# A change to a kernel

A Trainium2 kernel in raw Bass. Each change is traced through the code before it is run; then its result is given, and at the end why.

## The inputs

From the reference program:

~~~python
D_MODEL = 1024
BATCH = 1
SEQ = 512
DEPTH = 2
DEC_BATCH = 8
DEC_SEQ = 8
PAST_LEN = 2048
PAGE_SIZE = 128
N_EVEN = (DEPTH + 1) // 2
N_ODD = DEPTH // 2
HEAD_DIM = 64
H_DIFF = D_MODEL // 256
DV_DIFF = 2 * HEAD_DIM
H_DIL = D_MODEL // 128
ROT_DIM = HEAD_DIM // 4
ROPE_THETA = 500000.0
DIL_PATTERNS = ((128, 1), (512, 4), (2048, 16))
WIN_MAX = 2048
CONV_K = 31
D_CONV = D_MODEL
N_GROUPS = 4
E_PER_GROUP = 8
N_EXPERTS = N_GROUPS * E_PER_GROUP
TOP_K_INNER = 2
D_EXPERT = D_MODEL // 2
Q_BLOCK = 128
MOE_BLOCK = 128
EPS = 1e-6
NEG = -1e30
D_QK_DIFF = H_DIFF * HEAD_DIM
D_V_DIFF = H_DIFF * DV_DIFF
D_DIL = H_DIL * HEAD_DIM
D_PROJ = 4 * D_QK_DIFF + D_V_DIFF + 3 * D_DIL
D_MIX = D_V_DIFF + D_DIL
kernel_name = "hybrid_diffattn_dilated_conformer_hmoe_step"
~~~

The reference program's inputs, by name, type and shape:

~~~text
x_prompt: float32 [1, 512, 1024]
x_sample: float32 [8, 8, 1024]
cache_k_diff: float32 [1, 160, 128, 4, 128]
cache_v_diff: float32 [1, 160, 128, 4, 128]
cache_win_k: float32 [1, 8, 2048, 8, 64]
cache_win_v: float32 [1, 8, 2048, 8, 64]
state_conv: float32 [1, 8, 30, 1024]
page_table: int32 [8, 16]
norm_mix: float32 [2, 1024]
norm_ffn: float32 [2, 1024]
norm_final: float32 [1024]
w_in_attn: float32 [1, 1024, 3072]
lambda_q1: float32 [1, 64]
lambda_k1: float32 [1, 64]
lambda_q2: float32 [1, 64]
lambda_k2: float32 [1, 64]
subln_gain: float32 [1, 128]
w_out_attn: float32 [1, 1024, 1024]
w_pw1: float32 [1, 1024, 2048]
b_pw1: float32 [1, 2048]
w_dw: float32 [1, 31, 1024]
b_dw: float32 [1, 1024]
ln_conv_gain: float32 [1, 1024]
ln_conv_bias: float32 [1, 1024]
w_pw2: float32 [1, 1024, 1024]
b_pw2: float32 [1, 1024]
w_router_group: float32 [2, 1024, 4]
w_router_expert: float32 [2, 4, 1024, 8]
w_exp_gate: float32 [2, 32, 1024, 512]
w_exp_up: float32 [2, 32, 1024, 512]
w_exp_down: float32 [2, 32, 512, 1024]
~~~

## The kernel

This version passes the check below. Parts that the changes do not touch are left out, as marked.

~~~python
import math
from contextlib import ExitStack
import numpy as np
import concourse.bass as bass
from concourse import mybir
P = 128
D = 1024
KC = D // P
TP, TS = 512, 64
T = TP + TS
NT = 5
NB, NQ = 8, 8
PAST, PAGE = 2048, 128
NPG = PAST // PAGE
HD = 64
HA = 4
NEG = -1e30
EPS = 1e-6
SCALE = HD ** -0.5
LAM_INIT = 0.8 - 0.6 * math.exp(-0.3 * 0)
PATTERNS = ((128, 1), (512, 4), (2048, 16))
NE, F = 32, 512
HB = 64
NX = 20
NPB, NXP = NE // 2, NX // 2
CK = 31
NWIN = 1280
UE = CK - 1 + TP + NB * (CK - 1 + NQ)
FAR = 4.0e6
HALF = T // 2
def rows(t):
    return P if t < 4 else TS
def log_count(dist):
    dist = np.asarray(dist)
    n = sum(((dist >= 0) & (dist % d == 0) & (dist <= w)).astype(np.float32) for w, d in PATTERNS)
    return np.where(n > 0, np.log(np.maximum(n, 1)), NEG).astype(np.float32)
# ... lines 37 to 87 left out
PARAMS = [("gain", 32), ("subln", 1), ("w_dw", KC * CK), ("b_dw", KC), ("ln_g", KC), ("ln_b", KC),
          ("b_pw1", 16), ("router", 2 * KC * 36), ("lambdas", 4)]
def build(nc, x_prompt, x_sample, ck, cv, wk, wv, st_rows, st_cols, ptab, w_in, w_out, w_pw1, w_pw2,
# ... lines 91 to 93 left out
    ALU, ACT, AX = mybir.AluOpType, mybir.ActivationFunctionType, mybir.AxisListType
    ctx = ExitStack()
    def sb(name, shape, dt=f32):
        return ctx.enter_context(nc.sbuf_tensor(name, shape, dt))
    def sem(name):
        return ctx.enter_context(nc.semaphore(name))
    def scratch(name, shape):
        return nc.dram_tensor(name, shape, f32).ap()
# ... lines 102 to 106 left out
    act_t = sb("act_t", [P, KC, T])
# ... lines 108 to 119 left out
    st = sb("st", [P, 112])
    sti = sb("sti", [P, NB * NPG], i32)
    pt_sb = sti[0:1, :]
    def C(name):
        a, w = ccol[name]
        return cst[:, a:a + w]
    def PR(name):
        a, w = pcol[name]
        return par[:, a:a + w]
    xt = x[:, :].rearrange("p (t d) -> p t d", t=NT)
    ident, ones = C("ident"), C("ones")
    gain = PR("gain").rearrange("p (u k) -> p u k", u=4)
    router = PR("router").rearrange("p (l k e) -> p l k e", l=2, k=KC)
    rope = C("rope").rearrange("p (t s d) -> p t s d", t=NT, s=2)
    codes = C("codes").rearrange("p (s t c) -> p s t c", s=2, t=NT)
    def B(a, n, *shape):
        v = big[:, a:a + n]
        if len(shape) == 2:
            v = v.rearrange("p (a b) -> p a b", a=shape[0])
        elif len(shape) == 3:
            v = v.rearrange("p (a b c) -> p a b c", a=shape[0], b=shape[1])
        return v
    def X(a, n, *shape):
        v = x[:, a:a + n]
        if len(shape) == 2:
            v = v.rearrange("p (a b) -> p a b", a=shape[0])
        elif len(shape) == 3:
            v = v.rearrange("p (a b c) -> p a b c", a=shape[0], b=shape[1])
        return v
    qT = [B(0, 2048, 4, 512), B(6144, 2048, 4, 512)]
    kT = [B(2048, 2048, 4, 512), B(8192, 2048, 4, 512)]
    vP = [B(4096, 2048, 4, 512), B(10240, 2048, 4, 512)]
    qS = [B(12288, 576, 9, 4, 16), B(12800, 576, 9, 4, 16)]
    kS = [B(13312, 256, 4, 64), B(13568, 256, 4, 64)]
    vS = [B(13824, 512), B(14336, 512)]
    zrow = X(0, 2048, 4, 512)
    PTsb = X(0, 2048, 2, 2, 512)
    Ex = X(2048, 2048, 2, 2, 512)
    orow = X(4096, 256, 2, 128)
    rtmp = X(4352, 256, 4, 8, 8)
    S_d, S_w = B(0, 2112), B(2112, 1344)
    KTs = B(3456, 4096, 8, 512)
    PT_d, PT_w = B(7552, 2176, 17, 128), B(9728, 1408, 11, 128)
    aux = X(0, 2048, 4, 512)
    O_all = [X(2048, 1024, 8, 128), X(3072, 1024, 8, 128)]
    Qcur = X(4096, 256, 2, 4, 32)
    comb, csq = B(0, 1024, 8, 128), B(1024, 1024, 8, 128)
    xn = B(11776, 2048, 2, D)
    Xg, XgT = B(0, 2048, 2, D), B(2048, 2048, 2, KC, P)
    sg, hb, hbT = B(4096, 512), B(4608, 512), B(5120, 512, 4, P)
    Y = B(5632, 2048, 2, D)
    y01 = B(7680, 4096, 2, 2, D)
    u_ext = B(0, KC * UE, KC, UE)
    cc = B(KC * UE, KC * T, KC, T)
    sig = B(11376, 2 * T, 2, T)
    mr = B(12528, 2 * T, 2, T)
    brow = big[0:1, 13680:13680 + D]
    crow_p, crow_s = B(12528, D)[0:CK - 1], B(12528 + D, D)[0:TS]
    osq = X(4608, 128)
    gf = B(0, D)
    ps = ctx.enter_context(nc.psum_tensor("ps", [P, 8, 512], f32))
    waited = sem("waited")
    stage = {n: sem(f"stage_{n}") for n in ("pe", "act", "dve", "pool")}
    act_step, dve_step, pool_step = sem("act_step"), sem("dve_step"), sem("pool_step")
    loaded = [sem(f"loaded{s}") for s in range(6)]
    consts_in, table_io = sem("consts_in"), sem("table_io")
    rows_out2 = [sem(f"rows_out_{i}") for i in range(2)]
    out_done, copy_done = sem("out_done"), sem("copy_done")
    norm_sq, norm_rows, norm_tr, norm_ev = sem("norm_sq"), sem("norm_rows"), sem("norm_tr"), sem("norm_ev")
    z_mm, z_copy, z_rope, z_tr, z_tev = sem("z_mm"), sem("z_copy"), sem("z_rope"), sem("z_tr"), sem("z_tev")
    z_out = [sem(f"z_out{i}") for i in range(4)]
    a_s, a_max, a_exp, a_p, a_t, a_ptev = sem("a_s"), sem("a_max"), sem("a_exp"), sem("a_p"), sem("a_t"), sem("a_ptev")
    r_slot = sem("r_slot")
    a_o, a_sq, a_row, a_ot, a_cat = sem("a_o"), sem("a_sq"), sem("a_row"), sem("a_ot"), sem("a_cat")
    q_ready, t_done, te_act, te_dve, s_mm = sem("q_ready"), sem("t_done"), sem("te_act"), sem("te_dve"), sem("s_mm")
    sd_ev, sw_ev, max_ready, exp_done = sem("sd_ev"), sem("sw_ev"), sem("max_ready"), sem("exp_done")
    pt_done, ptev_act, ptev_dve, pv_done, o_ev = sem("pt_done"), sem("ptev_act"), sem("ptev_dve"), sem("pv_done"), sem("o_ev")
    aux_in = [sem("auxk_in"), sem("auxv_in")]
    f_mm, f_ev, x_first, x_in = sem("f_mm"), sem("f_ev"), sem("x_first"), sem("x_in")
    p_mm, p_ev = sem("p_mm"), sem("p_ev")
    r_mm, r_ev, r_exp = sem("r_mm"), sem("r_ev"), sem("r_exp")
    lam_mm, lam_exp, lam_ready, zeroed = sem("lam_mm"), sem("lam_exp"), sem("lam_ready"), sem("zeroed")
    moe = []
    for l in range(2):
        for kind in ("m", "x"):
# ... lines 205 to 216 left out
    class Steps:
        def __init__(self, eng, s):
            self.eng, self.s, self.base, self.k = eng, s, 0, 0
        @property
        def n(self):
            return self.base + self.k
        def start(self, base):
            self.base, self.k = base, 0
        def __call__(self, ins):
            ins.then_inc(self.s, 1)
            self.k += 1
            return ins
        def done(self):
            self.eng.wait_ge(self.s, self.n)
    NAMES = ("pe", "act", "dve", "pool")
    class Fence:
        def __init__(self, eng, name):
            self.eng, self.name, self.n = eng, name, 0
        def __call__(self):
            self.n += 1
            self.eng.drain().then_inc(stage[self.name], 1)
            for o in NAMES:
                self.eng.wait_ge(stage[o], self.n)
# ... lines 240 to 242 left out
    PER_BATCH = [128, 128, 128, 128, 112, 112]
    AFTER_BATCH = [16 + NB * n for n in PER_BATCH]
    def slot(s, a):
        return ring[:, s, :].rearrange("p (a n) -> p a n", a=a)
    def eslots(par):
        return (2, 3, 4) if par == 0 else (5, 0, 1)
    def moe_base(l, s):
        return AFTER_BATCH[s] + (16 if s < 2 else 0) + l * (16 * 16 + 16)
    qtab = {0: 0, 1: 1, 3: 2, 4: 3}
    def stores_before(k):
        return sum(1 for i in range(k % 4, k, 4) if i // NT in (1, 3) and i < 4 * NT)
    GROUPS = [None, (0, 0, 4, 0), (0, 4, 4, 512), (1, 0, 4, 1024), (1, 4, 4, 1536),
              (4, 0, 4, 0), (4, 4, 4, 512), (None, 0, 2, 1024)]
    CHUNKS = [(0, range(0, 4)), (0, range(4, 8)), (0, range(8, 12)), (0, range(12, 16)), (0, range(16, 17)),
              (1, range(0, 4)), (1, range(4, 8)), (1, range(8, 11))]
    ITEMS = [(qt, kind, c) for qt in range(4) for c in range(4) for kind in (0, 1)]
    NI = len(ITEMS)
    rcol = {"n": 0}
    def R(*shape):
        n = int(np.prod(shape))
        a = rcol["n"]
        rcol["n"] += n
        return B(a, n, *shape) if len(shape) > 1 else B(a, n)
    L = R(NT, 36)
    g_max, g_sub, g_exp, g_hit, g_top = R(NT), R(NT, 4), R(NT, 4), R(NT, 4), R(NT)
    g_one, g_pen, g_sum, e_all = R(NT, 4), R(NT, 4), R(NT), R(NT, NE)
    m_1, m_2, top, hit = R(NT), R(NT), R(NT), R(NT, NE)
    one = [R(NT, NE), R(NT, NE)]
    e_dif, e_exp, both = R(NT), R(NT), R(NT, NE)
    rank, slot_f, pick = R(NT, NE), R(NT, NE), R(NT, NE)
# ... lines 273 to 277 left out
    NTB = NPB + NXP
    tokI, codeI = sti[:, 0:NTB], sti[:, NTB:2 * NTB]
    tokS, codeS, slotI = sti[:, 52:54], sti[:, 54:56], sti[:, 100:110]
    XE, XN = 56, 56 + NX
    wdw = PR("w_dw").rearrange("p (c j) -> p c j", c=KC)
    us = u_ext[:, :, CK - 1 + TP:].rearrange("p c (b w) -> p c b w", b=NB)
    PE_CH = (KC - 2, KC - 1)
    block = ctx.enter_context(nc.Block())
    @block.sync
    def _(sp):
# ... lines 288 to 333 left out
        def first_free(i):
            if i < 6:
                sp.wait_ge(z_mm, 5 * (i + 1))
            else:
                sp.wait_ge(stage["dve"], 3)
                sp.wait_ge(stage["pe"], 3)
                sp.wait_ge(stage["act"], 3)
                sp.wait_ge(stage["pool"], 3)
        request(0, first_free)
        with sp.Fori(1, NB) as b:
            def later_free(i):
                if i in (0, 1, 4, 6):
                    sp.wait_ge(t_done, (b - 1) * 28 + {0: 8, 1: 16, 4: 24, 6: 28}[i])
                    sp.sem_inc(waited)
                else:
                    sp.wait_ge(pv_done, (b - 1) * 8 + {2: 2, 3: 4, 5: 7, 7: 8}[i] + 1)
                    sp.sem_inc(waited)
            request(b, later_free)
        wo = w_out.rearrange("(k p) (n c) -> n p k c", p=P, n=2)
        for n in range(2):
            sp.wait_ge(t_done, (NB - 1) * 28 + 8 * (n + 1))
            sp.dma_start(slot(n, 8), wo[n]).then_inc(loaded[n], 16)
        def expert_load(l, e, par, kind, done):
            t = eslots(par)[kind]
            src = (w_g, w_u, w_d)[kind][bass.ds(e + NE * l, 1)].rearrange("a r c -> (a r) c")
            src = src.rearrange("(k p) c -> p k c", p=P)
            sp.dma_start(slot(t, 8 if kind < 2 else 4), src).then_inc(loaded[t] if done is None else done, 16)
        def moe_weights(l):
            m, mx = moe[2 * l], moe[2 * l + 1]
# ... lines 363 to 380 left out
            with sp.Fori(1, NPB) as j:
                for kind in range(3):
# ... lines 383 to 388 left out
                    for par_ in range(2):
                        expert_load(l, 2 * j + par_, par_, kind, None)
            sp.wait_ge(r_slot, 2 * l + 2)
            n_pairs = sp.value_load(sti[0:1, XN:XN + 1], min_val=0, max_val=NXP)
            with sp.Fori(0, NXP) as j:
# ... lines 394 to 419 left out
    def _(act):
        A = Steps(act, act_step)
        fence = Fence(act, "act")
        A_ = nc.scalar.activation
        def copy(o, i):
            return A_(o, i, ACT.Copy)
        def norm(u):
            for t in range(NT):
                r = rows(t)
                if t:
                    A.done()
                A(A_(xn[0:r, 0, :], xt[0:r, t, :], ACT.Square, accum_out=st[0:r, t:t + 1]))
            A.done()
            act.drain().then_inc(norm_sq, 1)
        act.wait_ge(lam_mm, 1)
        A_(st[:, 20:22], ps[:, 7, 0:2], ACT.Exp).then_inc(lam_exp, 1)
        act.wait_ge(x_first, 32)
        act.wait_ge(zeroed, 1)
# ... lines 438 to 440 left out
        for n in range(6):
            for t in range(NT):
# ... lines 443 to 457 left out
                else:
                    dst = vP[n // 4][:, t, :] if t < 4 else vS[n // 4][0:r, :]
                    copy(dst, bank).then_inc(z_copy, 1)
        fence()
        for s in range(NI + 3):
            if s < NI:
                qt, kind, c = ITEMS[s]
                n = (qt + 1) * P
                act.wait_ge(a_max, s + 1)
                if s > 1:
# ... lines 468 to 470 left out
                for j in range(2):
                    a = 2 * (s % 2) + j
                    A_(Ex[:, s % 2, j, 0:n], ps[:, a, 0:n], ACT.Exp, bias=st[:, 32 + a:33 + a],
                       scale=(SCALE if kind == 0 else 1.0), accum_out=st[:, 36 + a:37 + a]).then_inc(a_exp, 1)
            m = s - 1
            if 0 <= m < NI:
                qt, kind, c = ITEMS[m]
                n = (qt + 1) * P
                act.wait_ge(a_t, m + 1)
                if m > 1:
                    act.wait_ge(a_o, m - 1)
                if kind == 0:
                    copy(PTsb[:, m % 2, 0, 0:n], ps[:, 4, 0:n]).then_inc(a_ptev, 1)
                else:
                    copy(PTsb[:, m % 2, :, 0:n], ps[:, 4:6, 0:n]).then_inc(a_ptev, 1)
            m = s - 2
            if 0 <= m < NI and ITEMS[m][1] == 0:
                act.wait_ge(a_o, m + 1)
                if m > 0:
                    act.wait_ge(a_row, m)
                if A.k:
                    A.done()
                A(A_(osq, ps[:, 6, 0:P], ACT.Square, accum_out=st[:, 44:45]))
                A.done()
                act.drain().then_inc(a_sq, 1)
        fence()
        fence()
        with act.Fori(0, NB) as b:
            def tev(g):
                nb = GROUPS[g][2]
                for c in (0, 2):
                    act.wait_ge(t_done, b * 28 + 4 * (g - 1) + c + 1)
                    act.wait_ge(s_mm, (b * 8 + (0 if g <= 2 else g - 1)) + 1)
                    copy(KTs[:, 4 * (g % 2) + c, 0:nb * P], ps[:, 0, 0:nb * P]).then_inc(te_act, 1)
            def sd(g):
                act.wait_ge(s_mm, b * 8 + g + 2)
                act.wait_ge(pv_done, b * 8 + 1)
                copy(S_d[:, (g - 1) * 512:g * 512], ps[:, 2 + g % 2, :]).then_inc(sd_ev, 1)
            tev(1); tev(2); sd(1); tev(3); sd(2); tev(4); sd(3); tev(5); sd(4); tev(6)
            act.wait_ge(max_ready, b * 2 + 1)
            A_(S_d, S_d, ACT.Exp, bias=st[:, 48:49], scale=SCALE, accum_out=st[:, 50:51]).then_inc(exp_done, 1)
            tev(7)
            act.wait_ge(max_ready, b * 2 + 2)
            A_(S_w, S_w, ACT.Exp, bias=st[:, 49:50], scale=1.0, accum_out=st[:, 51:52]).then_inc(exp_done, 1)
            for k in (1, 3, 5):
                w, blocks = CHUNKS[k]
# ... lines 517 to 528 left out
        def silu_step(m, n):
            act.wait_ge(m["g"], n + 2)
            act.wait_ge(m["hb"], n + 1)
            A_(sg, ps[:, 0, :], ACT.Silu).then_inc(m["silu"], 1)
        def hbt_step(m, n):
            act.wait_ge(m["ht"], n + 2)
            act.wait_ge(m["y"], 2 * n + 1)
            copy(hbT, ps[:, 4, :].rearrange("p (k c) -> p k c", k=4)).then_inc(m["hbt"], 1)
        def y_step(m, n, par_, used):
            for h in range(2):
                act.wait_ge(m["y"], 2 * n + h + 2)
                if used is not None and h == 0:
                    act.wait_ge(m[f"scattered{par_}"], used)
                copy(Y[:, par_, h * 512:(h + 1) * 512], ps[:, 5 + h, :]).then_inc(m["yev"], 1)
        def layer_ffn(l):
            norm(1 + 2 * l)
            fence()
            act.wait_ge(r_ev, 3 * l + 1)
            A_(g_exp, g_sub, ACT.Exp).then_inc(r_exp, 1)
            act.wait_ge(r_ev, 3 * l + 2)
            A_(e_exp, e_dif, ACT.Exp).then_inc(r_exp, 1)
            fence()
            m, mx = moe[2 * l], moe[2 * l + 1]
# ... lines 552 to 568 left out
        for ch in range(KC):
# ... lines 570 to 573 left out
            A_(sig[:, ch % 2, :].rearrange("p (h n) -> p h n", h=2), ps[:, bank + 2:bank + 4, 0:HALF],
               ACT.Sigmoid, bias=PR("b_pw1")[:, 8 + ch:9 + ch], scale=1.0).then_inc(pw_sig, 1)
            if ch in (4, 5):
                c = PE_CH[ch - 4]
# ... lines 578 to 583 left out
        def tap_sums(i):
            c = PE_CH[i]
            A_(cc[:, c, 0:TP], ps[:, 2 * i, :], ACT.Identity, bias=PR("b_dw")[:, c:c + 1], scale=1.0)
            A_(cc[:, c, TP:T], ps[:, 2 * i + 1, 0:TS], ACT.Identity, bias=PR("b_dw")[:, c:c + 1], scale=1.0)
# ... lines 588 to 595 left out
        for ch in range(KC):
            if ch > 1:
                act.wait_ge(ln_sums, ch)
            A_(sig[:, ch % 2, :], cc[:, ch, :], ACT.Square).then_inc(ln_squares, 1)
        act.wait_ge(ln_steps, 2)
        A_(mr[:, 1, :], mr[:, 1, :], ACT.Sqrt).then_inc(ln_squares, 1)
        for ch in range(KC):
            act.wait_ge(ln_steps, ch + 3)
# ... lines 604 to 610 left out
    def _(dve):
        V = nc.vector
        S = Steps(dve, dve_step)
        fence = Fence(dve, "dve")
        def link(ins):
            S(ins)
            S.done()
# ... lines 618 to 623 left out
        S.done()
        dve.drain().then_inc(lam_ready, 1)
        dve.wait_ge(lam_exp, 1)
        link(V.tensor_tensor(st[:, 25:26], st[:, 20:21], st[:, 21:22], ALU.subtract))
        link(V.tensor_scalar(st[:, 25:26], st[:, 25:26], LAM_INIT, None, ALU.add))
        link(V.scalar_tensor_tensor(st[:, 24:25], C("coef_lam"), st[:, 25:26], C("coef_one"), ALU.mult, ALU.add))
        link(V.tensor_scalar(st[:, 25:26], st[:, 25:26], -1.0, None, ALU.mult))
        def rstd(o, i, n):
            p, w = o.shape
            v, half, t = (st[0:p, a:a + w] for a in (70, 78, 86))
            link(V.tensor_scalar(v, i, 1.0 / n, EPS, ALU.mult, ALU.add))
            link(V.tensor_scalar(half, v, -0.5, None, ALU.mult))
            link(V.tensor_scalar(t.bitcast(i32), v.bitcast(i32), 1, None, ALU.arith_shift_right))
            link(V.tensor_scalar(o.bitcast(i32), t.bitcast(i32), -1, 0x5f3759df, ALU.mult, ALU.add))
            for _ in range(3):
                link(V.tensor_tensor(t, o, o, ALU.mult))
                link(V.tensor_tensor(t, t, half, ALU.mult))
                link(V.scalar_tensor_tensor(o, t, 1.5, o, ALU.add, ALU.mult))
        def norm(u):
            dve.wait_ge(norm_sq, u + 1)
            rstd(st[:, 5:10], st[:, 0:5], D)
            def turned(t):
                r = rows(t)
                dve.wait_ge(norm_tr, NT * u + t + 1)
                src = ps[:, 2 * (t % 2):2 * (t % 2) + 2, :].rearrange("p a (k c) -> p (a k) c", k=4)
                V.tensor_tensor(act_t[:, :, t * P:t * P + r], src[:, :, 0:r],
                                gain[:, u, :].unsqueeze(2).broadcast_to((P, KC, r)), ALU.mult).then_inc(norm_ev, 1)
            for t in range(NT):
                r = rows(t)
# ... lines 653 to 663 left out
        def z_turned(n, t, k):
            dve.wait_ge(z_tr, k + 1)
            src = ps[:, k % 2, :].rearrange("p (h c) -> p h c", h=4)
            w = n // 3
            if t < 4:
                dst = (kT if n in (1, 4) else qT)[w]
                V.tensor_copy(dst[:, :, t * P:(t + 1) * P], src).then_inc(z_tev, 1)
            elif n in (1, 4):
                V.tensor_copy(kS[w], src[:, :, 0:TS]).then_inc(z_tev, 1)
            else:
                for j in range(2):
                    p = slice(64 * j, 64 * j + 64)
                    for h in range(4):
                        ins = V.tensor_copy(qS[w][p, 0:NB, h, 8 * j:8 * j + 8],
                                            src[p, h, 0:TS].rearrange("p (b q) -> p b q", b=NB))
                        if j == 1 and h == 3:
                            ins.then_inc(z_tev, 1)
        link(V.memset(B(12288, 1024), 0.0))
        prev = None
        i_z = 0
        for n in range(6):
            for t in range(NT):
# ... lines 686 to 693 left out
                x1, x2 = z3[:, :, 0:8], z3[:, :, 8:16]
                cos = rope[0:r, t, 0:1, :].broadcast_to((r, 8, 8))
                sin = rope[0:r, t, 1:2, :].broadcast_to((r, 8, 8))
                S(V.tensor_tensor(rtmp[0:r, 0], x1, cos, ALU.mult))
                S(V.tensor_tensor(rtmp[0:r, 1], x2, sin, ALU.mult))
                S(V.tensor_tensor(rtmp[0:r, 2], x2, cos, ALU.mult))
                S(V.tensor_tensor(rtmp[0:r, 3], x1, sin, ALU.mult))
                S.done()
                S(V.tensor_tensor(x1, rtmp[0:r, 0], rtmp[0:r, 1], ALU.subtract))
                V.tensor_tensor(x2, rtmp[0:r, 2], rtmp[0:r, 3], ALU.add).then_inc(z_rope, 1)
                if prev:
                    z_turned(*prev)
                prev = (n, t, k)
        z_turned(*prev)
        fence()
        for s in range(NI + 3):
            if s < NI:
                qt, kind, c = ITEMS[s]
                n = (qt + 1) * P
                a = 2 * (s % 2)
                dve.wait_ge(a_s, s + 1)
                if 2 * (s - 1) > 0:
                    dve.wait_ge(a_exp, 2 * (s - 1))
                sc = ps[:, a:a + 2, 0:n]
                if kind == 0:
                    diag = ps[:, a:a + 2, n - P:n]
                    link(V.tensor_tensor(diag, diag, C("causal").unsqueeze(1).broadcast_to((P, 2, P)), ALU.add))
                else:
                    msk = C("dilated")[:, (3 - qt) * P:].unsqueeze(1).broadcast_to((P, 2, n))
                    link(V.scalar_tensor_tensor(sc, sc, SCALE, msk, ALU.mult, ALU.add))
                link(V.tensor_reduce(st[:, 32 + a:34 + a], sc, AX.X, ALU.max))
                V.tensor_scalar(st[:, 32 + a:34 + a], st[:, 32 + a:34 + a], -SCALE if kind == 0 else -1.0, None,
                                ALU.mult).then_inc(a_max, 1)
            m = s - 2
            if 0 <= m < NI:
                a = 2 * (m % 2)
                dve.wait_ge(a_o, m + 1)
                if m > 1:
                    dve.wait_ge(a_ot, m - 1)
                if ITEMS[m][1] == 0:
                    dve.wait_ge(a_sq, sum(1 for i in range(m + 1) if ITEMS[i][1] == 0))
                    rstd(st[:, 45:46], st[:, 44:45], P)
                    V.tensor_scalar(orow[:, m % 2, :], ps[:, 6, 0:P], st[:, 45:46], None, ALU.mult).then_inc(a_row, 1)
                else:
                    V.tensor_tensor(orow[:, m % 2, :].rearrange("p (j d) -> p j d", j=2),
                                    ps[:, 6, 0:P].rearrange("p (j d) -> p j d", j=2),
                                    st[:, 40 + a:42 + a].unsqueeze(2).broadcast_to((P, 2, HD)),
                                    ALU.mult).then_inc(a_row, 1)
            m = s - 3
            if 0 <= m < NI:
                qt, kind, c = ITEMS[m]
                dve.wait_ge(a_ot, m + 1)
                dst = act_t[:, 4 * kind + c, qt * P:(qt + 1) * P]
                if kind == 0:
                    V.tensor_scalar(dst, ps[:, 7, 0:P], PR("subln"), 1.0 - LAM_INIT, ALU.mult,
                                    ALU.mult).then_inc(a_cat, 1)
                else:
                    V.tensor_copy(dst, ps[:, 7, 0:P]).then_inc(a_cat, 1)
            if s < NI:
                qt, kind, c = ITEMS[s]
                n = (qt + 1) * P
                a = 2 * (s % 2)
                dve.wait_ge(a_exp, 2 * (s + 1))
                if s > 1:
                    dve.wait_ge(a_row, s - 1)
                rc = st[:, 40 + a:42 + a]
                if kind == 0:
                    link(V.reciprocal(rc, st[:, 36 + a:38 + a]))
                    S(V.tensor_scalar(Ex[:, s % 2, 0, 0:n], Ex[:, s % 2, 0, 0:n], rc[:, 0:1], None, ALU.mult))
                    link(V.tensor_tensor(rc[:, 1:2], rc[:, 1:2], st[:, 25:26], ALU.mult))
                    V.scalar_tensor_tensor(Ex[:, s % 2, 0, 0:n], Ex[:, s % 2, 1, 0:n], rc[:, 1:2],
                                           Ex[:, s % 2, 0, 0:n], ALU.mult, ALU.add).then_inc(a_p, 1)
                else:
                    V.reciprocal(rc, st[:, 36 + a:38 + a]).then_inc(a_p, 1)
        fence()
        S(V.memset(Qcur, 0.0))
        S(V.memset(ps[:, 6:8, 0:P], 0.0))
        S.done()
        for w in range(2):
            ins = V.tensor_copy(Qcur[:, w, :, 0:16], qS[w][:, 0, :, :])
        S(ins)
        S.done()
        dve.drain().then_inc(q_ready, 1)
        fence()
        steps0 = S.n
        PER = 6
        with dve.Fori(0, NB) as b:
            S.start(b * PER + steps0)
            def tev(g):
                nb = GROUPS[g][2]
                for c in (1, 3):
                    dve.wait_ge(t_done, b * 28 + 4 * (g - 1) + c + 1)
                    dve.wait_ge(s_mm, (b * 8 + (0 if g <= 2 else g - 1)) + 1)
                    V.tensor_copy(KTs[:, 4 * (g % 2) + c, 0:nb * P], ps[:, 1, 0:nb * P]).then_inc(te_dve, 1)
            def sw(g):
                dve.wait_ge(s_mm, b * 8 + g + 2)
                dve.wait_ge(pv_done, b * 8 + 1)
                at, n = (g - 5) * 512, GROUPS[g][2] * P
                V.scalar_tensor_tensor(S_w[:, at:at + n], ps[:, 2 + g % 2, 0:n], SCALE,
                                       C("old_win")[:, at:at + n], ALU.mult, ALU.add).then_inc(sw_ev, 1)
# ... lines 794 to 838 left out
        rstd(st[0:32, 54:62], st[0:32, 54:62], P)
        V.tensor_tensor(c32, c32, st[0:32, 54:62].unsqueeze(2).broadcast_to((32, NB, P)), ALU.mult).then_inc(f_ev, 1)
        dve.wait_ge(f_mm, 2)
        new = act_t[:, :, TP:T].rearrange("p k (b q) -> p k b q", b=NB)
# ... lines 843 to 850 left out
        def residual(u):
            for i in range(2 * NT):
                n, t = divmod(i, NT)
                r = rows(t)
                dve.wait_ge(p_mm, u * 2 * NT + i + 1)
                xx = xt[0:r, t, n * 512:(n + 1) * 512]
                V.tensor_tensor(xx, xx, ps[0:r, i % 4, :], ALU.add).then_inc(p_ev, 1)
# ... lines 858 to 860 left out
        def hb_step(m, n):
            dve.wait_ge(m["u"], n + 2)
            dve.wait_ge(m["silu"], n + 2)
            dve.wait_ge(m["ht"], n + 1)
            V.tensor_tensor(hb, sg, ps[:, 1, :], ALU.mult).then_inc(m["hb"], 1)
        def xgt_step(l, m, n, par_, free):
            dve.wait_ge(m["xt"], n + 1)
            if free is not None:
                dve.wait_ge(m["u"], free + 1)
            V.tensor_tensor(XgT[:, par_], ps[:, 2:4, :].rearrange("p a (k c) -> p (a k) c", k=4),
                            gain[:, 1 + 2 * l, :].unsqueeze(2).broadcast_to((P, KC, P)),
                            ALU.mult).then_inc(m["xgt"], 1)
        def layer_ffn(l):
# ... lines 874 to 880 left out
            def wide_(a, n):
                return a.unsqueeze(2).broadcast_to((P, NT, n))
            def first_hit(o, v, m, rank_, n, top_, tmp):
                link(V.tensor_tensor(tmp, v, wide_(m, n), ALU.is_equal))
                link(V.tensor_tensor(tmp, tmp, rank_.unsqueeze(1).broadcast_to((P, NT, n)), ALU.mult))
                link(V.tensor_reduce(top_, tmp, AX.X, ALU.max))
                link(V.tensor_tensor(o, tmp, wide_(top_, n), ALU.is_equal))
# ... lines 888 to 933 left out
            for s in range(2):
                link(V.tensor_tensor(pick, slot_f, one[s], ALU.mult))
                link(V.tensor_reduce(slots[:, s], pick, AX.X, ALU.add))
            V.tensor_copy(slotI, slots.rearrange("p s t -> p (s t)")).then_inc(r_slot, 1)
            r0 = slice(0, 1)
            link(V.tensor_tensor(x_hit[r0], incl[r0].unsqueeze(1).broadcast_to((1, NX, NE)),
# ... lines 940 to 944 left out
            link(V.tensor_reduce(x_exp[r0, 0:1], x_pair[r0], AX.X, ALU.add))
            V.tensor_copy(sti[r0, XN:XN + 1], x_exp[r0, 0:1]).then_inc(r_slot, 1)
            dve.wait_ge(r_mm, 3 * l + 3)
            link(V.tensor_copy(sti[:, 0:2 * NTB], ps[:, 5, 0:2 * NTB]))
# ... lines 949 to 979 left out
        def gate(ch):
            bank = 4 * (ch % 2)
            ba = PR("b_pw1")[:, ch:ch + 1]
            dve.wait_ge(pw_sig, ch + 1)
            S(V.scalar_tensor_tensor(u_ext[:, ch, CK - 1:CK - 1 + HALF], ps[:, bank, 0:HALF], ba,
                                     sig[:, ch % 2, 0:HALF], ALU.add, ALU.mult))
            rest = TP - HALF
            S(V.scalar_tensor_tensor(u_ext[:, ch, CK - 1 + HALF:CK - 1 + TP], ps[:, bank + 1, 0:rest], ba,
                                     sig[:, ch % 2, HALF:TP], ALU.add, ALU.mult))
            V.scalar_tensor_tensor(us[:, ch, :, CK - 1:], ps[:, bank + 1, rest:HALF].rearrange("p (b q) -> p b q", b=NB),
                                   ba, sig[:, ch % 2, TP:T].rearrange("p (b q) -> p b q", b=NB),
                                   ALU.add, ALU.mult).then_inc(glu, 1)
        def taps(ch):
            dve.wait_ge(glu, ch + 1)
            S.done()
            for j in range(CK):
                for o, i in ((cc[:, ch, 0:TP], u_ext[:, ch, j:j + TP]),
                             (cc[:, ch, TP:T].rearrange("p (b q) -> p b q", b=NB), us[:, ch, :, j:j + NQ])):
                    if j == 0:
                        S(V.tensor_scalar(o, i, wdw[:, ch, 0:1], PR("b_dw")[:, ch:ch + 1], ALU.mult, ALU.add))
                    else:
                        dve.wait_ge(dve_step, S.n - 1)
                        S(V.scalar_tensor_tensor(o, i, wdw[:, ch, j:j + 1], o, ALU.mult, ALU.add))
# ... lines 1003 to 1015 left out
        link(V.tensor_scalar(mean.rearrange(halves, h=2), ps[:, 0:2, 0:HALF], 1.0 / D, None, ALU.mult))
        V.tensor_tensor(cc, cc, mean.unsqueeze(1).broadcast_to((P, KC, T)), ALU.subtract).then_inc(ln_steps, 1)
        dve.wait_ge(ln_sums, KC + 1)
        V.tensor_scalar(inv.rearrange(halves, h=2), ps[:, 2:4, 0:HALF], 1.0 / D, EPS, ALU.mult, ALU.add).then_inc(ln_steps, 1)
# ... lines 1020 to 1038 left out
    def _(pe):
        fence = Fence(pe, "pe")
        mm = nc.tensor.matmul
        def turn(o, i, n=P):
            return nc.tensor.transpose(o, i, ident[0:n, 0:n])
        def norm(u):
            for t in range(NT):
                r = rows(t)
                pe.wait_ge(norm_rows, NT * u + t + 1)
                if t >= 2:
                    pe.wait_ge(norm_ev, NT * u + t - 1)
                for k in range(KC):
                    ins = turn(ps[:, 2 * (t % 2) + k // 4, (k % 4) * P:(k % 4) * P + r],
                               xn[0:r, t % 2, k * P:(k + 1) * P], r)
                ins.then_inc(norm_tr, 1)
# ... lines 1054 to 1058 left out
        def z_turn(n, t, k):
            r = rows(t)
            pe.wait_ge(z_rope, k + 1)
            if k > 1:
                pe.wait_ge(z_tev, k - 1)
            for h in range(4):
                ins = turn(ps[:, k % 2, h * P:h * P + r], zrow[0:r, k % 4, h * P:(h + 1) * P], r)
            ins.then_inc(z_tr, 1)
# ... lines 1067 to 1085 left out
        for s in range(NI + 3):
            if s < NI:
# ... lines 1088 to 1091 left out
                for j in range(2):
                    p = slice(64 * j, 64 * j + 64)
                    ins = mm(ps[:, 2 * (s % 2) + j, 0:n], qT[kind][p, c, qt * P:(qt + 1) * P],
                             kT[kind][p, c, 0:n], start=True, stop=True)
                ins.then_inc(a_s, 1)
            m = s - 2
            if 0 <= m < NI:
                qt, kind, c = ITEMS[m]
                pe.wait_ge(a_ptev, m + 1)
                if m > 0:
                    pe.wait_ge(a_row, m)
                nj = 2 if kind else 1
                for j in range(nj):
                    w = P // nj
                    for kb in range(qt + 1):
                        ins = mm(ps[:, 6, j * w:(j + 1) * w], PTsb[:, m % 2, j, kb * P:(kb + 1) * P],
                                 vP[kind][:, kb, c * P + j * w:c * P + (j + 1) * w],
                                 start=(kb == 0), stop=(kb == qt))
                ins.then_inc(a_o, 1)
            m = s - 1
            if 0 <= m < NI:
                qt, kind, c = ITEMS[m]
                pe.wait_ge(a_p, m + 1)
                if m > 0:
                    pe.wait_ge(a_ptev, m)
                for j in range(2 if kind else 1):
                    for kb in range(qt + 1):
                        ins = turn(ps[:, 4 + j, kb * P:(kb + 1) * P], Ex[:, m % 2, j, kb * P:(kb + 1) * P])
                ins.then_inc(a_t, 1)
            m = s - 3
            if 0 <= m < NI:
                pe.wait_ge(a_row, m + 1)
                if m > 0:
                    pe.wait_ge(a_cat, m)
                turn(ps[:, 7, 0:P], orow[:, m % 2, :]).then_inc(a_ot, 1)
        fence()
        fence()
        with pe.Fori(0, NB) as b:
            def turn_keys(g):
                s, first, nb, _ = GROUPS[g]
                if g in (1, 3, 5):
                    pe.wait_ge(loaded[s], b * PER_BATCH[s] + 16 + PER_BATCH[s])
                if g == 7:
                    pe.wait_ge(aux_in[0], b * 16 + 16)
                for c in range(4):
                    u = 4 * (g - 1) + c
                    pe.wait_ge((te_act, te_dve)[c % 2], b * 14 + u // 2 + 1)
                    for i in range(nb):
                        blk = aux[:, i, c * P:(c + 1) * P] if s is None else slot(s, 8)[:, first + i, c * P:(c + 1) * P]
                        ins = turn(ps[:, c % 2, i * P:(i + 1) * P], blk)
                    ins.then_inc(t_done, 1)
            def scores(g):
# ... lines 1144 to 1234 left out
        fence()
        def project(u, src, done):
            for i in range(2 * NT):
                n, t = divmod(i, NT)
                r = rows(t)
                if t == 0:
                    pe.wait_ge(loaded[n], done[n])
                if i >= 4:
                    pe.wait_ge(p_ev, u * 2 * NT + i - 3)
# ... lines 1244 to 1251 left out
        def xt_step(m, n, par_, gathered):
            pe.wait_ge(m[f"gathered{par_}"], gathered)
            pe.wait_ge(m["xgt"], n + 1)
            for k in range(KC):
                ins = turn(ps[:, 2 + k // 4, (k % 4) * P:(k % 4 + 1) * P], Xg[:, par_, k * P:(k + 1) * P])
            ins.then_inc(m["xt"], 1)
        def gu_step(m, n, par_, weights):
            pe.wait_ge(m["xgt"], n + 2)
            for i, (name, used) in enumerate((("g", "silu"), ("u", "hb"))):
                pe.wait_ge(m[used], n + 1)
                weights(i)
                for k in range(KC):
                    for w in range(2):
                        half = slice(w * HB, (w + 1) * HB)
                        ins = mm(ps[half, i, :], XgT[:, par_, k, half], slot(eslots(w)[i], 8)[:, k, :],
                                 start=(k == 0), stop=(k == KC - 1))
                ins.then_inc(m[name], 1)
# ... lines 1269 to 1307 left out
            def weights(turns):
                def w(kind):
                    for par_ in range(2):
                        s = eslots(par_)[kind]
                        pe.wait_ge(loaded[s], turns * 16 + moe_base(l, s))
                return w
# ... lines 1314 to 1331 left out
                        def x_weights(kind):
                            pe.wait_ge(x_loaded[l][kind], j * 64 + (par_ + 1) * 32)
# ... lines 1334 to 1354 left out
        def diagonal_taps(i):
            c = PE_CH[i]
            pe.wait_ge(diagonals, i + 1)
            pe.wait_ge(glu, c + 1)
            for j in range(CK):
                tap = slot(2 + i, 32)[:, j, :]
                mm(ps[:, 2 * i, :], tap, u_ext[:, c, j:j + TP], start=(j == 0), stop=(j == CK - 1))
                ins = mm(ps[:, 2 * i + 1, 0:TS].rearrange("p (b q) -> p b q", b=NB), tap, us[:, c, :, j:j + NQ],
                         start=(j == 0), stop=(j == CK - 1))
            ins.then_inc(pw_mm, 1)
# ... lines 1365 to 1392 left out
    def _(pool):
        G = Steps(pool, pool_step)
        fence = Fence(pool, "pool")
        IDX = bass.IndirectOffsetOnAxis
        def load_x(src_p, src_s):
            pool.dma_start(xt[:, 0:4, :], src_p.rearrange("(t p) d -> p t d", p=P)).then_inc(x_in, 16)
            pool.dma_start(xt[0:TS, 4, :], src_s).then_inc(x_in, 16)
# ... lines 1400 to 1410 left out
        for n in range(6):
            for t in range(NT):
# ... lines 1413 to 1417 left out
                if n in qtab:
                    k = qtab[n] * NT + t
                    pool.wait_ge(z_rope, k + 1)
                    src = zrow[0:rows(t), k % 4, :]
                    pool.dma_start(dst, src).then_inc(z_out[k % 4], 16)
                else:
                    pool.wait_ge(z_copy, n * NT + t + 1)
                    src = vP[n // 4][:, t, :] if t < 4 else vS[n // 4][0:TS, :]
                    pool.dma_start(dst, src).then_inc(out_done, 16)
                    n_v += 1
        for i in range(4):
# ... lines 1429 to 1434 left out
        def layer_ffn(l):
# ... lines 1436 to 1441 left out
            fence()
            pool.wait_ge(r_slot, 2 * l + 1)
            for s in range(2):
                for t in range(NT):
# ... lines 1446 to 1456 left out
            def gather_dma(mm_, par_):
                pool.indirect_dma_start(Xg[:, par_, :], None, h_rows[l], IDX(tokS[:, par_:par_ + 1], 0),
                                        bounds_check=T - 1, oob_is_err=False).then_inc(mm_[f"gathered{par_}"], 16)
            def scatter_dma(mm_, par_):
                pool.indirect_dma_start(y_rows[l], IDX(codeS[:, par_:par_ + 1], 0), Y[:, par_, :], None,
                                        bounds_check=2 * T - 1, oob_is_err=False).then_inc(mm_[f"scattered{par_}"], 16)
            def do_gather(mm_, xt_needed, par_, block_, ready):
                if xt_needed is not None:
                    pool.wait_ge(mm_["xt"], xt_needed)
                    pool.sem_inc(waited)
                pool.tensor_copy(tokS[:, par_:par_ + 1], tokI[:, block_]).then_inc(tok_ready, 1)
                pool.wait_ge(tok_ready, ready)
                pool.sem_inc(waited)
                gather_dma(mm_, par_)
            def do_scatter(mm_, n, par_, block_, used, ready):
                pool.wait_ge(mm_["yev"], 2 * n + 3)
                pool.sem_inc(waited)
                if used is not None:
                    pool.wait_ge(mm_[f"scattered{par_}"], used)
                    pool.sem_inc(waited)
                pool.tensor_copy(codeS[:, par_:par_ + 1], codeI[:, block_]).then_inc(code_ready, 1)
                pool.wait_ge(code_ready, ready)
                pool.sem_inc(waited)
                scatter_dma(mm_, par_)
# ... lines 1481 to 1491 left out
            def extra_gather(i, par_, block_, copies):
                pool.tensor_copy(tokS[:, par_:par_ + 1], sti[:, block_]).then_inc(x_tok[l], 1)
                pool.wait_ge(x_tok[l], copies)
                pool.sem_inc(waited)
                gather_dma(mx, par_)
# ... lines 1497 to 1543 left out
        layer_ffn(1)
        pool.dma_start(gf, vecs[1:2, :].broadcast_to((P, D))).then_inc(x_in, 16)
        for t in range(NT):
            r = rows(t)
            pool.wait_ge(norm_rows, 4 * NT + t + 1)
            dst = y_p[t * P:(t + 1) * P] if t < 4 else y_s
            pool.dma_start(dst, xn[0:r, t % 2, :]).then_inc(rows_out2[t % 2], 16)
        for i in range(2):
            pool.wait_ge(rows_out2[i], 16 * (3 - i) * 3)
    ctx.close()
_OUTS = [(1, 512, 1024), (8, 8, 1024), (1, 1, 512, 4, 128), (1, 1, 512, 4, 128), (1, 8, 8, 4, 128), (1, 8, 8, 4, 128),
         (1, 1, 512, 8, 64), (1, 1, 512, 8, 64), (1, 8, 2048, 8, 64), (1, 8, 2048, 8, 64), (1, 1, 30, 1024), (1, 8, 30, 1024)]
_VIEWS = [(512, 1024), (64, 1024), (512, 512), (512, 512), (64, 512), (64, 512),
          (512, 512), (512, 512), (8, 2048, 512), (8, 2048, 512), (30, 1024), (8, 30, 1024)]
def kernel(**inputs):
# ... lines 1559 to 1563 left out
    def cols(v, n):
        return v.reshape(n, P).T
    def pad(v):
        return _np.concatenate([v.reshape(-1), _np.zeros(P - HD, v.dtype)]).reshape(P, 1)
# ... lines 1568 to 1578 left out
    st = a["state_conv"][0]
# ... lines 1580 to 1590 left out
    for i, v in enumerate(arrays):
        v = _np.ascontiguousarray(v)
        given[f"in_{i}"] = v
        args.append(nc.dram_tensor(f"in_{i}", v.shape, _mybir.dt.from_np(v.dtype), kind="ExternalInput").ap())
    for i, shape in enumerate(_VIEWS):
        args.append(nc.dram_tensor(f"out_{i}", shape, _mybir.dt.float32, kind="ExternalOutput").ap())
# ... lines 1597 to 1600 left out
~~~

## The check

Each version is built for the chip and then run in the instruction-level simulator with its race detector on. The run must end, and the outputs must be finite and agree with the reference within bounds. A version can fail by a data race, a semaphore race, a deadlock, NaN or inf, wrong values, a read of memory that it has not written, or a refusal by the build. The simulator fills memory that was never written with NaN and refuses most reads of bytes that still belong to an earlier tile.

## Change 1, to the kernel above

~~~diff
--- before.py
+++ after.py
@@ -156,6 +156,7 @@
     PTsb = X(0, 2048, 2, 2, 512)
     Ex = X(2048, 2048, 2, 2, 512)
     orow = X(4096, 256, 2, 128)
+    orow4 = X(4352, 512, 4, 128)
     rtmp = X(4352, 256, 4, 8, 8)
     S_d, S_w = B(0, 2112), B(2112, 1344)
     KTs = B(3456, 4096, 8, 512)
@@ -175,7 +176,7 @@
     mr = B(12528, 2 * T, 2, T)
     brow = big[0:1, 13680:13680 + D]
     crow_p, crow_s = B(12528, D)[0:CK - 1], B(12528 + D, D)[0:TS]
-    osq = X(4608, 128)
+    osq = X(4864, 128)
     gf = B(0, D)
     ps = ctx.enter_context(nc.psum_tensor("ps", [P, 8, 512], f32))
     waited = sem("waited")
@@ -189,7 +190,7 @@
     z_mm, z_copy, z_rope, z_tr, z_tev = sem("z_mm"), sem("z_copy"), sem("z_rope"), sem("z_tr"), sem("z_tev")
     z_out = [sem(f"z_out{i}") for i in range(4)]
     a_s, a_max, a_exp, a_p, a_t, a_ptev = sem("a_s"), sem("a_max"), sem("a_exp"), sem("a_p"), sem("a_t"), sem("a_ptev")
-    r_slot = sem("r_slot")
+    r_slot, a_norm = sem("r_slot"), sem("a_norm")
     a_o, a_sq, a_row, a_ot, a_cat = sem("a_o"), sem("a_sq"), sem("a_row"), sem("a_ot"), sem("a_cat")
     q_ready, t_done, te_act, te_dve, s_mm = sem("q_ready"), sem("t_done"), sem("te_act"), sem("te_dve"), sem("s_mm")
     sd_ev, sw_ev, max_ready, exp_done = sem("sd_ev"), sem("sw_ev"), sem("max_ready"), sem("exp_done")
@@ -257,6 +258,8 @@
               (1, range(0, 4)), (1, range(4, 8)), (1, range(8, 11))]
     ITEMS = [(qt, kind, c) for qt in range(4) for c in range(4) for kind in (0, 1)]
     NI = len(ITEMS)
+    def turned_before(m):
+        return sum(1 + (ITEMS[i][2] == 3) for i in range(m) if ITEMS[i][1] == 1)
     rcol = {"n": 0}
     def R(*shape):
         n = int(np.prod(shape))
@@ -485,14 +488,16 @@
                     copy(PTsb[:, m % 2, :, 0:n], ps[:, 4:6, 0:n]).then_inc(a_ptev, 1)
             m = s - 2
             if 0 <= m < NI and ITEMS[m][1] == 0:
-                act.wait_ge(a_o, m + 1)
-                if m > 0:
-                    act.wait_ge(a_row, m)
+                qt, kind, c = ITEMS[m]
+                act.wait_ge(a_row, m + 1)
+                if qt > 0:
+                    act.wait_ge(a_norm, qt)
                 if A.k:
                     A.done()
-                A(A_(osq, ps[:, 6, 0:P], ACT.Square, accum_out=st[:, 44:45]))
-                A.done()
-                act.drain().then_inc(a_sq, 1)
+                A(A_(osq, orow4[:, c, :], ACT.Square, accum_out=st[:, 44 + c:45 + c]))
+                if c == 3:
+                    A.done()
+                    act.drain().then_inc(a_sq, 1)
         fence()
         fence()
         with act.Fori(0, NB) as b:
@@ -706,6 +711,8 @@
                 prev = (n, t, k)
         z_turned(*prev)
         fence()
+        def recip(m):
+            return st[:, 54 + 2 * (m % 3):56 + 2 * (m % 3)]
         for s in range(NI + 3):
             if s < NI:
                 qt, kind, c = ITEMS[s]
@@ -724,39 +731,14 @@
                 link(V.tensor_reduce(st[:, 32 + a:34 + a], sc, AX.X, ALU.max))
                 V.tensor_scalar(st[:, 32 + a:34 + a], st[:, 32 + a:34 + a], -SCALE if kind == 0 else -1.0, None,
                                 ALU.mult).then_inc(a_max, 1)
-            m = s - 2
-            if 0 <= m < NI:
-                a = 2 * (m % 2)
-                dve.wait_ge(a_o, m + 1)
-                if m > 1:
-                    dve.wait_ge(a_ot, m - 1)
-                if ITEMS[m][1] == 0:
-                    dve.wait_ge(a_sq, sum(1 for i in range(m + 1) if ITEMS[i][1] == 0))
-                    rstd(st[:, 45:46], st[:, 44:45], P)
-                    V.tensor_scalar(orow[:, m % 2, :], ps[:, 6, 0:P], st[:, 45:46], None, ALU.mult).then_inc(a_row, 1)
-                else:
-                    V.tensor_tensor(orow[:, m % 2, :].rearrange("p (j d) -> p j d", j=2),
-                                    ps[:, 6, 0:P].rearrange("p (j d) -> p j d", j=2),
-                                    st[:, 40 + a:42 + a].unsqueeze(2).broadcast_to((P, 2, HD)),
-                                    ALU.mult).then_inc(a_row, 1)
-            m = s - 3
-            if 0 <= m < NI:
-                qt, kind, c = ITEMS[m]
-                dve.wait_ge(a_ot, m + 1)
-                dst = act_t[:, 4 * kind + c, qt * P:(qt + 1) * P]
-                if kind == 0:
-                    V.tensor_scalar(dst, ps[:, 7, 0:P], PR("subln"), 1.0 - LAM_INIT, ALU.mult,
-                                    ALU.mult).then_inc(a_cat, 1)
-                else:
-                    V.tensor_copy(dst, ps[:, 7, 0:P]).then_inc(a_cat, 1)
             if s < NI:
                 qt, kind, c = ITEMS[s]
                 n = (qt + 1) * P
                 a = 2 * (s % 2)
                 dve.wait_ge(a_exp, 2 * (s + 1))
-                if s > 1:
-                    dve.wait_ge(a_row, s - 1)
-                rc = st[:, 40 + a:42 + a]
+                if s > 2:
+                    dve.wait_ge(a_row, s - 2)
+                rc = recip(s)
                 if kind == 0:
                     link(V.reciprocal(rc, st[:, 36 + a:38 + a]))
                     S(V.tensor_scalar(Ex[:, s % 2, 0, 0:n], Ex[:, s % 2, 0, 0:n], rc[:, 0:1], None, ALU.mult))
@@ -765,6 +747,37 @@
                                            Ex[:, s % 2, 0, 0:n], ALU.mult, ALU.add).then_inc(a_p, 1)
                 else:
                     V.reciprocal(rc, st[:, 36 + a:38 + a]).then_inc(a_p, 1)
+            m = s - 2
+            if 0 <= m < NI:
+                qt, kind, c = ITEMS[m]
+                dve.wait_ge(a_o, m + 1)
+                if kind == 0:
+                    if qt > 0:
+                        dve.wait_ge(a_ot, turned_before(8 * qt))
+                    V.tensor_copy(orow4[:, c, :], ps[:, 6, 0:P]).then_inc(a_row, 1)
+                else:
+                    if m > 4:
+                        dve.wait_ge(a_ot, turned_before(m - 4) + 1)
+                    V.tensor_tensor(orow[:, c % 2, :].rearrange("p (j d) -> p j d", j=2),
+                                    ps[:, 6, 0:P].rearrange("p (j d) -> p j d", j=2),
+                                    recip(m).unsqueeze(2).broadcast_to((P, 2, HD)), ALU.mult).then_inc(a_row, 1)
+                if (kind, c) == (1, 3):
+                    dve.wait_ge(a_sq, qt + 1)
+                    dve.wait_ge(a_row, m)
+                    rstd(st[:, 60:64], st[:, 44:48], P)
+                    V.tensor_tensor(orow4, orow4, st[:, 60:64].unsqueeze(2).broadcast_to((P, 4, P)),
+                                    ALU.mult).then_inc(a_norm, 1)
+            m = s - 3
+            if 0 <= m < NI and ITEMS[m][1] == 1:
+                qt, kind, c = ITEMS[m]
+                done = turned_before(m)
+                q = slice(qt * P, (qt + 1) * P)
+                dve.wait_ge(a_ot, done + 1)
+                V.tensor_copy(act_t[:, 4 + c, q], ps[:, 7, 0:P]).then_inc(a_cat, 1)
+                if c == 3:
+                    dve.wait_ge(a_ot, done + 2)
+                    V.tensor_scalar(act_t[:, 0:4, q], ps[:, 7, :].rearrange("p (c q) -> p c q", c=4), PR("subln"),
+                                    1.0 - LAM_INIT, ALU.mult, ALU.mult).then_inc(a_cat, 1)
         fence()
         S(V.memset(Qcur, 0.0))
         S(V.memset(ps[:, 6:8, 0:P], 0.0))
@@ -1119,11 +1132,19 @@
                         ins = turn(ps[:, 4 + j, kb * P:(kb + 1) * P], Ex[:, m % 2, j, kb * P:(kb + 1) * P])
                 ins.then_inc(a_t, 1)
             m = s - 3
-            if 0 <= m < NI:
+            if 0 <= m < NI and ITEMS[m][1] == 1:
+                qt, kind, c = ITEMS[m]
+                done = turned_before(m)
                 pe.wait_ge(a_row, m + 1)
-                if m > 0:
-                    pe.wait_ge(a_cat, m)
-                turn(ps[:, 7, 0:P], orow[:, m % 2, :]).then_inc(a_ot, 1)
+                if done:
+                    pe.wait_ge(a_cat, done)
+                turn(ps[:, 7, 0:P], orow[:, c % 2, :]).then_inc(a_ot, 1)
+                if c == 3:
+                    pe.wait_ge(a_norm, qt + 1)
+                    pe.wait_ge(a_cat, done + 1)
+                    for h in range(4):
+                        ins = turn(ps[:, 7, h * P:(h + 1) * P], orow4[:, h, :])
+                    ins.then_inc(a_ot, 1)
         fence()
         fence()
         with pe.Fori(0, NB) as b:
~~~

### Trace

1. The hunks in order.
   - Views: `orow4 = X(4352, 512, 4, 128)` is added, and `osq` moves from X column 4608 to 4864.
   - Semaphores: `a_norm` is added. Helper: `turned_before(m)` is added.
   - ACT: Square reads `orow4[:, c, :]`, writes `st` column 44+c, waits `a_row` and `a_norm`, and raises `a_sq` once per `qt`.
   - DVE: `recip(m)` uses `st` 54..59. The s-2 and s-3 blocks move below the reciprocal block. Kind 0 copies bank 6 to `orow4`, and a batched `rstd` with multiply raises `a_norm`.
   - DVE s-3: it serves kind 1 only, with an extra four-head evacuation of bank 7 at c = 3.
   - PE s-3: it serves kind 1 only, with four extra turns at c = 3.

2. Views. `orow` covers 4096..4351, `orow4` 4352..4863 and `osq` 4864..4991. The `x` row spans NT*D = 5120 columns, given the view `xt`. `rtmp` shares 4352..4607, but its DVE use ends before the `fence()` that precedes this loop. `PTsb` and `Ex` end at 4095. The new regions do not overlap each other or live buffers.

3. Columns of `st`. The sums are 44..47, the outputs 60..63, and the scratch of `rstd` with w = 4 is 70..73, 78..81 and 86..89. `recip` takes 54/55, 56/57 and 58/59. Max and sum columns are 32..39. All are disjoint, and `st` has 112 columns.

4. Does a new reciprocal overwrite one still in use? `recip(s)` reuses the slot of s-3, and `dve.wait_ge(a_row, s - 2)` covers item s-3. For s = 3 it waits for 1, which is item 0. A kind 0 item's scalar use raised `a_p`, and `a_row` for it follows through the turns and `a_o`. Closed.

5. Bank 6. PE's PV for m waits `pe.wait_ge(a_row, m)`. Its sole remaining reader is the DVE instruction that raises `a_row`, since ACT now reads `orow4`. The old wait of ACT on `a_o` is therefore not needed for this bank. ACT's new `a_row, m + 1` orders its read after the copy.

6. Batched normalisation, at m = 7. `a_sq` >= 1 comes from ACT's Square at m = 6, c = 3, after `A.done()` and a drain. `dve.wait_ge(a_row, 7)` covers the copies of items 0, 2, 4 and 6. The chained `rstd` links complete before the multiply. For the next `qt`, ACT waits `a_norm, qt` before rewriting 44..47, so the earlier reads are over.

7. Counts of turns. ITEMS index is 8*qt + 2*c + kind. `turned_before`: for m = 1 it is 0, for 3 it is 1, for 5 it is 2, for 7 it is 3, for 8 it is 5. `orow` reuse at m = 5 waits `a_ot` >= turned_before(1)+1 = 1, and at m = 7 waits turned_before(3)+1 = 2. Each names the turn two kind 1 items earlier, which read the same half. At m = 9 it waits turned_before(5)+1 = 3, again the right turn.

8. First trips. At s = 2 DVE copies item 0 after `a_o` >= 1, without an `a_ot` wait as qt = 0. PE at s = 2 supplies `a_o` after `a_ptev` >= 1 from ACT at s = 1. At s = 4 DVE handles m = 2, then m = 1: it waits `a_ot` >= 1. PE at s = 4 turns item 1 after `a_row` >= 2 with done = 0. DVE raises `a_cat` to 1. This moves on. Trips s = 6 and s = 8 take items 3 and 5, leaving `a_ot` = 3 and `a_cat` = 3.

9. Trip s = 9. DVE's m = 7 is (kind 1, c 3): it writes `orow`, then raises `a_norm` to 1. Its m = 6 is kind 0, so the s-3 block does nothing. `a_cat` stays 3. ACT has done Square for m = 6 at s = 8, so `a_sq` is available and this trip does not stall.

10. Trip s = 10, DVE side. Can the first kind 0 item of a new `qt` pass its wait? m = s-2 = 8 gives qt = 1, kind 0, c = 0. It executes `dve.wait_ge(a_ot, turned_before(8 * qt))`, that is `a_ot` >= 5. This stands before DVE's s-3 block of the same trip.

11. Trip s = 10, PE side. m = s-3 = 7, done = 3. It waits `a_row` >= 8 (met at s = 9) and `a_cat` >= 3 (met), then turns `orow` into bank 7, so `a_ot` = 4. Then `pe.wait_ge(a_norm, 1)` is met, and `pe.wait_ge(a_cat, done + 1)` needs `a_cat` >= 4. Only after that do the four turns raise `a_ot` to 5.

12. Who raises `a_cat` to 4? The only source is DVE's `V.tensor_copy(act_t[:, 4 + c, q], ps[:, 7, 0:P]).then_inc(a_cat, 1)` for m = 7. It runs in trip s = 10, in the `m = s - 3` block, which follows the blocked `m = s - 2` block in DVE's program. The Trainium skill's architecture page gives each engine its own instruction stream with one program counter, and its PSUM page calls VectorE's queue strict FIFO, so the later copy cannot pass the wait. DVE holds for `a_ot` 5, PE holds for `a_cat` 4, and each needs the other.

13. Could anything else release the pair? No printed increment of `a_ot` or `a_cat` stands outside PE's and DVE's `m = s - 3` blocks, and no omitted region falls within the DVE loop. PE's omitted lines 1088-1091 sit before the scores and can only add earlier waits. ACT in trip 10 waits `a_row` >= 9 for item 8, which also never comes, so it joins the stall.

14. Bank 7 reuse. The later turns wait `a_cat` = done, so the four-head evacuation finishes before the next overwrite. No race is seen there before trip 10.

15. Weighing. The views, columns, reciprocal slots and bank 6 hand-offs hold through trip 9. The cycle at s = 10 is independent of timing: DVE's wait for all five turns of the first query tile stands ahead of the copy that PE requires before making the fifth. The forecast is a deadlock in the prompt attention loop.

Verdict before the run: it deadlocks (chance of passing: 2 in 100).

### Result

The version deadlocked.

~~~text
DeadlockException: Deadlock detected!
simulate(): machine quiescent with 24 timeline(s) still parked — deadlock:
  Core 0: DVE waits for PE, PE waits for DVE.
  The program has branches, so an instruction said to be still to come may never run.
  Core 0: DVE is stuck at I-2735 (TensorCopy, kernel.py:757): a_ot (Sem144) is 4 and must be >= 5. PE I-5558 (Matmult, kernel.py:1056) would add 1, but comes 3 instructions after I-5555, where PE is st
~~~

## Trying a fix

Step 12 already found this fault. The message matches it: DVE is stuck because `a_ot` is 4 and must be >= 5, and PE's I-5558, the increment to 5, comes 3 instructions after its own wait at I-5555. A repair can place the evacuation that raises `a_cat` to 4 ahead of DVE's wait.

~~~diff
--- before.py
+++ after.py
@@ -748,4 +748,15 @@
                 else:
                     V.reciprocal(rc, st[:, 36 + a:38 + a]).then_inc(a_p, 1)
+            m = s - 3
+            if 0 <= m < NI and ITEMS[m][1] == 1:
+                qt, kind, c = ITEMS[m]
+                done = turned_before(m)
+                q = slice(qt * P, (qt + 1) * P)
+                dve.wait_ge(a_ot, done + 1)
+                V.tensor_copy(act_t[:, 4 + c, q], ps[:, 7, 0:P]).then_inc(a_cat, 1)
+                if c == 3:
+                    dve.wait_ge(a_ot, done + 2)
+                    V.tensor_scalar(act_t[:, 0:4, q], ps[:, 7, :].rearrange("p (c q) -> p c q", c=4), PR("subln"),
+                                    1.0 - LAM_INIT, ALU.mult, ALU.mult).then_inc(a_cat, 1)
             m = s - 2
             if 0 <= m < NI:
@@ -768,15 +779,4 @@
                     V.tensor_tensor(orow4, orow4, st[:, 60:64].unsqueeze(2).broadcast_to((P, 4, P)),
                                     ALU.mult).then_inc(a_norm, 1)
-            m = s - 3
-            if 0 <= m < NI and ITEMS[m][1] == 1:
-                qt, kind, c = ITEMS[m]
-                done = turned_before(m)
-                q = slice(qt * P, (qt + 1) * P)
-                dve.wait_ge(a_ot, done + 1)
-                V.tensor_copy(act_t[:, 4 + c, q], ps[:, 7, 0:P]).then_inc(a_cat, 1)
-                if c == 3:
-                    dve.wait_ge(a_ot, done + 2)
-                    V.tensor_scalar(act_t[:, 0:4, q], ps[:, 7, :].rearrange("p (c q) -> p c q", c=4), PR("subln"),
-                                    1.0 - LAM_INIT, ALU.mult, ALU.mult).then_inc(a_cat, 1)
         fence()
         S(V.memset(Qcur, 0.0))
~~~

At s = 10 DVE now copies item 7 on `a_ot` 4 and raises `a_cat` to 4. PE makes the four turns, DVE evacuates them, and the wait for 5 is already met when item 8 is copied. The earlier wait needs only `a_row` and `a_norm` counts from trip 9. The remaining risk is a hazard after trip 10 that the deadlock hid, or a likely wait in PE's left-out lines; both look small. Chance of passing: 88 in 100.

The patched version passed the check.

The run confirms that the deadlock is gone and no second fault shows; on a chip the patched version was not run. The patch cures the fault and keeps the batching. It gives up copying item s-2 before item s-3 in all kind 1 trips; swapping where c is 3 would do. "The earlier wait needs only `a_row` and `a_norm` counts" is false: `a_cat` 3, `a_ptev` and `a_p` count too. The left-out PE wait was a guess.

## Why change 1 failed

The rule comes from the code: a wait must not precede, on its own engine, the instruction its release depends on. The old kernel escaped because `dve.wait_ge(a_ot, m - 1)` and `pe.wait_ge(a_cat, m)` asked only for work of earlier trips. A chip would hang too (not run): the Trainium skill's PSUM page calls VectorE's queue strict FIFO, and the cycle needs no timing.

The trace in hindsight. The forecast of a deadlock was right, and steps 10 to 12, which decided it, hold. The counts recompute: `turned_before` is 3 at item 7 and 5 at item 8, and trips 6 and 8 leave both semaphores at 3. Step 13 touched the left-out lines before the PE scores; the message shows that PE got past them to the turns. The views, `st` columns and bank 6 hand-offs of steps 2 to 6 are unchanged in the patched version, so the simulator had no objection to them there.

To carry over. When a pipelined loop batches work at the end of a group, take the first trip of the next group and check, on each engine, that no wait for the batch stands ahead of the instruction that the batch itself needs.
